# A change to a kernel

A Trainium2 kernel in raw Bass. Each change is traced through the code before it is run; then its result is given, and at the end why.

## The inputs

From the reference program:

~~~python
D_MODEL = 1024
BATCH = 1
SEQ = 1024
DEPTH = 2
DEC_BATCH = 8
DEC_SEQ = 16
PAST_LEN = 2048
CHUNK = 64
N_MIXERS = 2
N_CONV_LAYERS = (DEPTH + 1) // 2
N_HGRN_LAYERS = DEPTH // 2
CONV_K = 31
HG_HEADS = 8
HG_DK = D_MODEL // HG_HEADS
HG_DV = D_MODEL // HG_HEADS
HG_BLOCK = 16
D_FF = 2816
FFN_K = 3
EPS = 1e-6
kernel_name = 'hybrid_conformer_hgrn2_stream_step'
_drawn_inputs = setup_inputs
def setup_inputs(seed: int = 0) -> dict:
    key = jax.random.key(seed)
    ks = iter(jax.random.split(key, 32))
    def nrm(shape, scale):
        return jax.random.normal(next(ks), shape, jnp.float32) * scale
    D, F = D_MODEL, D_FF
    NC, NH = N_CONV_LAYERS, N_HGRN_LAYERS
    return {
        'x_prompt': nrm((BATCH, SEQ, D), 1.0),
        'x_sample': nrm((DEC_BATCH, DEC_SEQ, D), 1.0),
        'cache_conv': nrm((NC, DEC_BATCH, CONV_K - 1, D), 0.5),
        'state_hgrn': nrm((NH, DEC_BATCH, HG_HEADS, HG_DK, HG_DV), 0.5),
        'cache_ffn': nrm((DEPTH, DEC_BATCH, FFN_K - 1, 2 * F), 1.0),
        'norm_mix_w': 1.0 + nrm((DEPTH, D), 0.02),
        'norm_ffn_w': 1.0 + nrm((DEPTH, D), 0.02),
        'norm_final_w': 1.0 + nrm((D,), 0.02),
        'cv_w_pw1': nrm((NC, D, 2 * D), D ** -0.5),
        'cv_b_pw1': nrm((NC, 2 * D), 0.02),
        'cv_w_dw': nrm((NC, CONV_K, D), CONV_K ** -0.5),
        'cv_b_dw': nrm((NC, D), 0.02),
        'cv_ln_g': 1.0 + nrm((NC, D), 0.02),
        'cv_ln_b': nrm((NC, D), 0.02),
        'cv_w_pw2': nrm((NC, D, D), D ** -0.5),
        'cv_b_pw2': nrm((NC, D), 0.02),
        'hg_w_in': nrm((NH, D, 4 * D), D ** -0.5),
        'hg_lb_logits': nrm((NH, D), 0.5),
        'hg_norm_w': 1.0 + nrm((NH, D), 0.02),
        'hg_w_o': nrm((NH, D, D), D ** -0.5),
        'ff_w_up': nrm((DEPTH, D, 2 * F), D ** -0.5),
        'ff_b_up': nrm((DEPTH, 2 * F), 0.02),
        'ff_w_dw': nrm((DEPTH, FFN_K, 2 * F), FFN_K ** -0.5),
        'ff_b_dw': nrm((DEPTH, 2 * F), 0.02),
        'ff_w_down': nrm((DEPTH, F, D), F ** -0.5),
        'ff_b_down': nrm((DEPTH, D), 0.02),
    }
def setup_inputs(seed=0):
    import zlib
    import numpy as np
    out = dict(_drawn_inputs(seed))
    spreads = {}
    factors = {'norm_final_w': 8.2,
     'cv_ln_g': 2.974,
     'cv_ln_b': 3.327,
     'hg_norm_w': 22.359,
     'cv_b_pw2': 2.715,
     'ff_b_dw': 3.55,
     'ff_b_down': 2.781}
    for name, (base, spread) in spreads.items():
        noise = np.random.default_rng([zlib.crc32(name.encode()), seed]).standard_normal(out[name].shape)
        drawn = base * np.exp(spread * noise) if base else spread * noise
        out[name] = __import__('jax').numpy.asarray(drawn.astype(out[name].dtype))
    for name, factor in factors.items():
        out[name] = (out[name] * factor).astype(out[name].dtype)
    return out
~~~

## The kernel

This version passes the check below. Parts that the changes do not touch are left out, as marked.

~~~python
from contextlib import ExitStack
import concourse.bass as bass
from concourse import mybir
ALU = mybir.AluOpType
ACT = mybir.ActivationFunctionType
F32 = mybir.dt.float32
F32R = mybir.dt.float32r
U8 = mybir.dt.uint8
P = 128
D = 1024
SEQ = 1024
NB, NS = 8, 16
T = SEQ + NB * NS
KD = D // P
# ... lines 15 to 20 left out
FT = FF // P
FGROUPS = FT // 2
HEADS = 8
EPS = 1e-6
NCH = 3
COLS = SEQ // BLK + NB
BANK_GROUPS = 12
CW = T // NCH
# ... lines 29 to 31 left out
HALF, SUB = T // 2, T // 4
PAIRS = KD // 2
PRODUCTS = 7
RING = 6
RING_AT = (4, 1, 3, 5, 0, 2)
# ... lines 37 to 42 left out
U_PW2 = U_PW1 + 2 * KD
U_F0 = U_PW2 + KD
U_HG = U_F0 + FFN_UNITS
U_WO = U_HG + HG_BIGS
U_F1 = U_WO + KD
# ... lines 48 to 57 left out
T_F0 = T_PW2 + KD
T_HG = T_F0 + FFN_TILES
T_F1 = T_HG + KD
# ... lines 61 to 97 left out
def up_stored(layer, i, half):
    at = 0 if i == 0 and half == 0 else 6 * (i // 2) + (2 * (i % 2) + 1 if half else 2 if i % 2 else -2)
    return (D_F1 if layer else D_F0) + at
# ... lines 101 to 115 left out
class Count:
    def __init__(self, sem):
        self.sem, self.n, self.i, self.per = sem, 0, 0, 0
    def inc(self, ins):
        self.n += 1
        return ins.then_inc(self.sem, 1)
    def now(self):
        return self.n + self.i * self.per if self.per else self.n
    def enter(self, i, per):
        self.i, self.per, self.start = i, per, self.n
    def leave(self, times):
        assert self.n - self.start == self.per, (self.n - self.start, self.per)
        self.n = self.start + self.per * times
        self.i = self.per = 0
def build(nc, d_w, d_x, d_par, d_taps, d_ffp, d_fhist, d_chist, d_state, d_const, d_mask,
          o_y, o_convp, o_convs, o_hgp, o_hgs, o_ffn):
    with ExitStack() as ctx:
        def sb(name, shape, dt=F32):
            return ctx.enter_context(nc.sbuf_tensor(name, shape, dt))
        def sem(name):
            return ctx.enter_context(nc.semaphore(name))
        RSTD = sb("RSTD", [P, T])
        PAR = sb("PAR", [P, NPAR, KD])
        CONST = sb("CONST", [P, 2 * P + NB])
        IDENT = CONST[:, 0:P]
        ONES = CONST[:, P:2 * P]
        ROWM = CONST[:, 2 * P:2 * P + NB]
        NEG_MEAN = sb("NEG_MEAN", [P, P])[:]
        SMALL = sb("SMALL", [P, 3 + 2 * KD + TCH])
        EPSC = SMALL[:, 0:1]
# ... lines 146 to 150 left out
        ARENA_F = 17664
        XB_LOW = 6 * 4 * HALF + 2 * HALF
        def over(name, at, shape, dt=F32):
            with ExitStack() as here:
                if at:
                    here.enter_context(nc.sbuf_tensor(name + "_at", [P, at], F32))
                return here.enter_context(nc.sbuf_tensor(name, shape, dt))
        X_AT, XH_AT, W_AT = 0, KD * T, 3 * KD * T
        HGA_AT = W_AT + 6 * 1024
# ... lines 160 to 168 left out
        OPS = over("OPS", W_AT, [P, RING, 1024], F32R)
        RAW = [over("RAW0", XH_AT + RAW0_AT, [P, 2, 1024]), over("RAW1", X_AT + 4 * T, [P, 2, 1024])]
        U = over("U", XH_AT + U_AT, [P, 2, 2 + SEQ + NB * (2 + NS)])
        C = over("C", X_AT + KD * T - 2 * (SEQ + NB * (2 + NS)), [P, 2, SEQ + NB * (2 + NS)])
# ... lines 173 to 178 stand in the diff
        WRAW = sb("WRAW", [P, 2, 1024])
        WH = sb("WH", [P, 2, 1024], F32R)
        WL = sb("WL", [P, 2, 1024], F32R)
        HGA = sb("HGA", [P, ARENA_F])
        at = [0]
# ... lines 184 to 202 left out
        at[0] = squares_at
        CSQ = cut(3, T, of=HGA)
        CACC = WT_FLAT[:, 2 * BLK * SW:2 * BLK * SW + T]
        at[0] = 4 * T
# ... lines 207 to 213 left out
        at[0] = 3 * T
        DIAG = cut(T)
        at[0] = XB_LOW
        FFP = cut(2 * FT, 5)
        NEGB = cut(2 * FT)
        CB = cut(2 * FT)
        at[0] = 2 * (ARENA_F // 2) - 2 * T
        assert XB_LOW + 7 * 2 * FT <= at[0]
        FHIST = HGA[:, at[0]:at[0] + 4 * FT * NB].rearrange("p (a b) -> p a b", a=2 * FT)
        UOUT = HGA[:, at[0] + T:at[0] + T + 2 * FT * (2 + 2 * NB)].rearrange("p (a b) -> p a b", a=2 * FT)
        SQ_IN, ACC_IN = cut(1, T), cut(T)
        at[0] = 10 * T
        SQ = cut(2, T)
        ACC = cut(T)
        at[0] = 0
# ... lines 229 to 236 left out
        KT = cut(TCH, P, of=HGA)
        SC = cut(TCH, P, of=HGA)
        OSQ = cut(TCH, P, of=HGA)
        SIN = cut(NB, P, of=HGA)
# ... lines 241 to 246 stand in the diff
        IN_X = {(T4, 1): 0, (T1, 2): 1, (B22, 2): 2, (NT2, 2): 3}
        XL_AT = KD * T
        IN_XH = {(NT3, 2): (XL_AT, 1), (T4, 2): (XL_AT + T, 2), (B11, 2): (XL_AT + 2 * T, 3),
                 (B21, 2): (XL_AT + 3 * T, 4), (T1, 3): (FREE_AT, 4), (B11, 3): (XL_AT + 4 * T, 5),
# ... lines 251 to 266 left out
            return xb(s, p, True)[:, 1, :]
        def half(m, h):
            return X[:, m, h * HALF:(h + 1) * HALF]
# ... lines 270 to 276 stand in the diff
        OPENS = (0, 1, 3)
        def region(i, s):
# ... lines 279 to 292 stand in the diff
        def low_no(layer, s, p):
            return layer * len(LOWS) + LOWS.index((s, p)) + 1
        def sum_no(layer, s, p):
            return layer * len(SUMS) + SUMS.index((s, p)) + 1
        BANKS = ctx.enter_context(nc.psum_tensor("BANKS", [P, 8, 512], F32))
        PS, MB = BANKS[:, 0:2 * NCH, :], BANKS[:, 2 * NCH:8, :]
# ... lines 299 to 306 left out
        def big_place(what, h):
            p = 1 if (what, h) == ("Q", 0) else 0
            return PS[:, p * NCH:(p + 1) * NCH, 0:CW]
# ... lines 310 to 318 stand in the diff
        def part_chunks(l, part):
            if part == "A":
                return 0, A_CHUNKS
# ... lines 322 to 336 left out
        w_split = sem("w_split")
        ps_full = sem("ps_full")
        ps_free = [sem("ps_free0"), sem("ps_free1")]
        mb_full = sem("mb_full")
        mb_free = sem("mb_free")
# ... lines 342 to 364 left out
        sq_add = sem("sq_add")
# ... lines 366 to 373 left out
        var_full, root_rdy, spread_full = sem("var_full"), sem("root_rdy"), sem("spread_full")
# ... lines 375 to 381 left out
        g_rdy = sem("g_rdy")
        g_hi = sem("g_hi")
        g_lo = sem("g_lo")
# ... lines 385 to 390 stand in the diff
        res_kept = [sem(f"res_kept{p}") for p in range(PAIRS)]
        x_back = [sem(f"x_back{m}") for m in range(KD)]
        a_rdy, v_done = sem("a_rdy"), sem("v_done")
        hist_ld, g_kept, g_in = sem("hist_ld"), sem("g_kept"), sem("g_in")
# ... lines 395 to 410 left out
        def third(k):
            return slice(k * CW, (k + 1) * CW)
        def lin(i, per, c):
            return i * per + c if per else c
        def full(eng, n, i=0, per=0):
            eng.wait_ge(ps_full, lin(i, per, n + 1))
        def emptied(eng, n, i=0, per=0):
            eng.wait_ge(ps_free[n % 2], lin(i, per // 2, n // 2 + 1))
        def full_small(eng, what, h):
            eng.wait_ge(s_full, small_no(what, h) + 1)
        def emptied_small(eng, what, h):
            eng.wait_ge(s_free[small_place(what)], small_rank(what, h) + 1)
        def full_big(eng, what, h):
            eng.wait_ge(a_full, big_no(what, h) + 1)
        def emptied_big(eng, what, h):
            eng.wait_ge(a_free, big_no(what, h) + 1)
        def unit_tile(u):
# ... lines 428 to 431 left out
            if u < U_F0:
                return T_PW2 + u - U_PW2
            if u < U_HG:
                return ffn(u - U_F0, T_F0)
            if u < U_F1:
# ... lines 437 to 442 stand in the diff
                for t in range(2):
                    taps = bass.AP(WPD.tensor, (c * P + q * BLK) * WPAD + (1 - t) * BLK,
                                   [[1, BLK], [WPAD, BLK], [1, BLK]])
                    eng.dma_start(WT[own, :, t, own], taps).then_inc(wt_in, 16)
        block = ctx.enter_context(nc.Block())
        @block.sync
        def _(sp):
            def load(u, s):
                sp.dma_start(WRAW[:, s, :], d_w[u]).then_inc(raw_ld[s], 16)
            sp.dma_start(X[:, 0, :], d_x[0]).then_inc(x_in[0], 16)
            load(0, 0)
            for m in range(1, KD):
                sp.dma_start(X[:, m, :], d_x[m]).then_inc(x_in[m], 16)
                if m == 3:
# ... lines 457 to 471 stand in the diff
                def x_again(m):
                    sp.wait_ge(res_kept[m // 2], 32 * (layer + 1))
# ... lines 474 to 488 stand in the diff
                x_again(5)
                done(T1)
                x_again(6)
                done(NT3)
                down_load(1)
                x_again(7)
# ... lines 495 to 500 stand in the diff
            sp.wait_ge(wp_rdy, 1)
            sp.dma_start(WPD.rearrange("c p m -> p c m"), WP).then_inc(wp_out, 16)
            sp.wait_ge(wp_out, 16)
            sp.wait_ge(wt_zero, 1)
            blocks(sp, TOEPLITZ[0])
# ... lines 506 to 511 stand in the diff
                sp.wait_ge(w_split, u - 1)
                sp.dma_start(WRAW[:, u % 2, :], d_w[STORED[big]]).then_inc(raw_ld[u % 2], 16)
            for m in range(KD):
                u, cols = U_WO + m, slice(m * P, (m + 1) * P)
                sp.wait_ge(w_split, u - 1)
                of_heads = WRAW[:, u % 2, :].rearrange("p (h c) -> p h c", h=HEADS)
                sp.dma_start(of_heads[:, 0:HEADS - 1, :],
# ... lines 519 to 524 stand in the diff
                    sp.wait_ge(y_rdy, (KD - Y_POOL) * c + m - Y_POOL + 1)
                    sp.dma_start(o_y[m, :, third(c)], X[:, m, third(c)]).then_inc(outs, 16)
        @block.gpsimd
        def _(pool):
            def split(u, used=None):
# ... lines 530 to 541 left out
                nc.gpsimd.tensor_tensor(WL[:, s, :], WRAW[:, s, :], WH[:, s, :].bitcast(F32),
                                        ALU.subtract).then_inc(w_split, 1)
            def square(q0, m, sq=SQ, acc=ACC):
                pool.wait_ge(sq_rdy, q0 + m + 1)
                a = sq[:, m % sq.shape[1], :]
                if m == 0:
                    nc.gpsimd.tensor_copy(acc, a).then_inc(sq_add, 1)
                else:
# ... lines 550 to 556 stand in the diff
                    pool.wait_ge(op_lo, PRODUCTS * gi + 4)
                elif gi:
                    pool.wait_ge(op_lo, PRODUCTS * gi - 1)
# ... lines 560 to 583 stand in the diff
                up_low(i, layer, NT3, tmp(1))
                up_low(i, layer, B22, tmp(0))
# ... lines 586 to 594 stand in the diff
                pool.wait_ge(g_hi, layer * FGROUPS + 1)
                pool.wait_ge(up_done, PRODUCTS * (layer * FT + FT - 1) + NT2 + 1)
                nc.gpsimd.tensor_tensor(GHL[0][:, 1], GR[:], GHL[0][:, 0].bitcast(F32), ALU.subtract).then_inc(g_lo, 1)
                split(u0, used=(PRODUCTS * FT * (layer + 1) - 3, up_done))
# ... lines 599 to 604 stand in the diff
            split(1)
            pool.wait_ge(sq_add, Q_N0 + KD)
# ... lines 607 to 613 left out
            pool.wait_ge(mb_full, M_N0 + NCH)
# ... lines 615 to 617 left out
            for k in range(1, EARLY):
# ... lines 619 to 624 left out
                nc.gpsimd.tensor_tensor(MSUM, MSUM, X[:, k, :], ALU.add).then_inc(msum, 1)
# ... lines 626 to 628 left out
            for p in range(NCH * KD // 2):
                pool.wait_ge(ysq_rdy, 2 * p + 2)
                nc.gpsimd.tensor_tensor(LSQ[:, 2 * p, :], LSQ[:, 2 * p, :], LSQ[:, 2 * p + 1, :], ALU.add
                                        ).then_inc(pair_rdy, 1)
            for c in range(NCH):
# ... lines 634 to 641 stand in the diff
            for m in range(KD - 3):
                square(Q_HG, m)
            split(U_HG + 1)
            for m in range(KD - 3, KD):
# ... lines 646 to 653 stand in the diff
                square(Q_FIN, m)
            pool.wait_ge(x_scaled, Y_POOL)
# ... lines 656 to 661 left out
        def _(pe):
# ... lines 663 to 680 left out
            def big(n, u, i=0, per_n=0, per_u=0, lows=None, hand_over=False, between=None):
                pe.wait_ge(w_split, lin(i, per_u, u + 1))
# ... lines 683 to 688 left out
                product(n, parts, lows, hand_over, between).then_inc(ps_full, 1)
            def stats(m0, q0, acc=ACC):
                pe.wait_ge(sq_add, q0 + KD)
                for c in range(NCH):
                    if m0 + c >= 2:
                        pe.wait_ge(mb_free, m0 + c - 1)
                    nc.tensor.matmul(MB[:, (m0 + c) % 2, 0:CW], ONES, acc[:, third(c)],
                                     start=True, stop=True).then_inc(mb_full, 1)
            def ffn(layer, t0, u0, m0, q0, last=None):
                def product_part(i, s, pairs):
                    r = PRODUCTS * (layer * FT + i) + s
                    w, out = op(r), region(i, s)
                    for p in pairs:
# ... lines 702 to 704 left out
                        for q, (a, b) in enumerate(((0, 0), (0, 1), (1, 0))):
                            for c in range(2):
                                cols = slice(c * SUB, (c + 1) * SUB)
                                ins = nc.tensor.matmul(out[:, cols], w[:, a, p, :], x[:, b, cols],
                                                       start=s in OPENS and p == 0 and q == 0,
                                                       stop=p == PAIRS - 1 and q == 2, skip_group_check=True)
                    if p == PAIRS - 1:
# ... lines 712 to 718 stand in the diff
                        elif i == 1:
                            pe.wait_ge(mb_free, m0 + NCH)
                        else:
                            pe.wait_ge(read_v, 4 * (gi - 1))
                    elif s == B21:
                        if i == 0:
                            emptied(pe, t0 - 1)
                        else:
                            pe.wait_ge(read_v, 4 * (gi - 1) + 1)
                    elif s == NT2:
                        pe.wait_ge(read_a, 3 * gi + 1)
# ... lines 730 to 737 stand in the diff
                        pe.wait_ge(read_a, 3 * gi + 3)
                    else:
                        pe.wait_ge(read_v, 4 * gi + 2)
                every = range(PAIRS)
                for s in range(PRODUCTS):
                    ready(0, s)
                    product_part(0, s, every)
# ... lines 745 to 752 stand in the diff
                        ready(i, s)
                        product_part(i, s, every)
                pe.wait_ge(read_v, 4 * FT * (layer + 1) - 1)
                for j in range(FGROUPS):
                    pe.wait_ge(g_lo, layer * FGROUPS + j + 1)
                    for m in range(KD):
                        n, v = t0 + KD * j + m, u0 + 2 * j + m // 4
                        if m % 4 == 0:
                            pe.wait_ge(w_split, v + 1)
# ... lines 762 to 804 left out
            def first_unit():
# ... lines 806 to 811 left out
                for k in range(KD + 1):
# ... lines 813 to 815 left out
                    if k == 1:
                        pe.wait_ge(w_split, 1)
# ... lines 818 to 843 left out
                big(pw1_tile("V", c), U_PW1 + 2 * c + 1, between=with_conv(c - 1) if c - 1 in TOEPLITZ else None)
# ... lines 845 to 947 left out
                            ins = nc.tensor.matmul(big_place("V", 0)[:, c, :], w, x[:, k, third(c)],
                                                   start=(k == 0 and q == 0), stop=(k == KD - 1 and q == 2))
# ... lines 950 to 1021 left out
                    nc.tensor.matmul(chunk("O", c), VT[:, c, :], SC[:, c, :], start=True, stop=c in (0, PCH))
                    if 0 < c < PCH:
                        nc.tensor.matmul(chunk("O", c), ST[:, c - 1, :], q[:, c * P:(c + 1) * P],
                                         start=False, stop=True)
                for b in range(NB):
                    a = PCH * P + b * NS
                    ins = nc.tensor.matmul(chunk("O", PCH)[:, b * NS:(b + 1) * NS], SIN[:, b, :],
                                           q[:, a:a + NS], start=False, stop=True, skip_group_check=True)
                ins.then_inc(s_full, 1)
            def sums(h):
# ... lines 1032 to 1229 left out
        def _(act):
# ... lines 1231 to 1351 left out
            for c in range(NCH):
                for k in range(KD):
                    act.wait_ge(yn_rdy, KD * c + k + 1)
                    x = X[:, k, third(c)]
                    A(x, x, ACT.Silu, bias=PAR[:, C_LNB, k:k + 1], scale=PAR[:, C_LNG, k:k + 1]).then_inc(ln_out, 1)
# ... lines 1357 to 1364 left out
            def ffn(layer, t0, m0, q0, gain, late):
                def keep(m):
                    act.dma_start(XKEPT[m], X[:, m, :]).then_inc(res_kept[m // 2], 16)
                def square(m):
                    if m:
                        act.wait_ge(sq_add, q0 + m)
                    A(SQ_IN[:, 0, :], X[:, m, :], ACT.Square).then_inc(sq_rdy, 1)
                def freed(s, p):
                    if (s, p) == (B22, 2):
                        act.wait_ge(xb_lo, low_no(layer, T4, 1))
                        act.wait_ge(res_kept[1], 32 * (layer + 1))
                    elif (s, p) in IN_XH:
                        k = IN_XH[s, p][1]
                        full(act, t0 - 1) if k == KD else act.wait_ge(x_used, late + k)
# ... lines 1379 to 1382 left out
                def high(s, p):
                    freed(s, p)
                    out, g = xb(s, p)[:, 0, :], PAR[:, gain, 2 * p:2 * p + 1]
                    if s == B11:
                        ins = A(out, half(2 * p, 0), ACT.Identity, scale=g)
                    elif s == B21:
                        ins = A(out, half(2 * p + 1, 0), ACT.Identity, scale=PAR[:, gain, 2 * p + 1:2 * p + 2])
                    elif s == B22:
                        act.wait_ge(xb_y, layer * PAIRS + p + 1)
                        ins = A(out, whole(s, p), ACT.Identity)
                    else:
                        act.wait_ge(xb_sum, sum_no(layer, s, p))
# ... lines 1395 to 1412 stand in the diff
                        act.wait_ge(op_sum, 4 * gi + n)
                        source = tmp(t)
                    A(op(r)[:, 0], source, ACT.Copy).then_inc(op_hi, 1)
                xf = x_final(t0)
                xf(0)
                act.dma_start(FFP, d_ffp[layer]).then_inc(fpar_in, 16)
# ... lines 1419 to 1424 stand in the diff
                    xf(2 * p + 1)
                    keep(2 * p + 1)
                    square(2 * p + 1)
                    high(B21, p)
                    scaled(p)
                    for s in (NT2, T1, NT3, B22, T4):
                        high(s, p)
                for m in (4, 5):
# ... lines 1433 to 1438 stand in the diff
                xf(6)
                keep(6)
                square(6)
# ... lines 1442 to 1465 stand in the diff
                    A(U[:, half, 2:2 + HALF], region(i, s), ACT.Copy).then_inc(read_a, 1)
                def second_half(i, s, half):
                    A(U[:, half, 2 + HALF:2 + SEQ], region(i, s)[:, 0:SEQ - HALF], ACT.Copy)
                    A(streams(half), region(i, s)[:, SEQ - HALF:].rearrange("p (b s) -> p b s", b=NB), ACT.Copy
                      ).then_inc(read_a, 1)
                def tap(i, half):
                    gi, at = layer * FT + i, 2 * i + half
                    if half:
                        act.wait_ge(read_v, 4 * gi + 4)
                    else:
                        act.wait_ge(a_rdy, gi + 1)
                    if gi:
                        act.wait_ge(g_rdy, gi)
                        if half == 0:
                            act.wait_ge(g_kept, 32 * gi)
                    A(C[:, half, :], U[:, half, 2:EXT], ACT.Identity, bias=CB[:, at:at + 1],
                      scale=FFP[:, at, FW2:FW2 + 1]).then_inc(tap_done, 1)
                    bias = FFP[:, at, FBU:FBU + 1]
# ... lines 1484 to 1494 left out
                def done(i, s):
                    act.wait_ge(up_done, PRODUCTS * (layer * FT + i) + s + 1)
                def load_gates(j):
                    act.dma_start(GR[:], GKEPT[layer, 2 * j:2 * j + 2].rearrange("g p t -> p g t")).then_inc(g_in, 16)
# ... lines 1499 to 1506 left out
                for i in range(FT):
                    gi = layer * FT + i
# ... lines 1509 to 1516 left out
                    done(i, B11)
                    if gi:
# ... lines 1519 to 1537 stand in the diff
                        gates_high(0)
                    done(i, T1)
                    if gi:
                        act.wait_ge(v_done, gi)
                    second_half(i, T1, 1)
                    if i:
                        spill(i - 1)
                    if i < FT - 1:
                        for s in range(2, RING):
                            cast(i + 1, s)
                act.wait_ge(g_lo, layer * FGROUPS + 1)
                load_gates(1)
# ... lines 1550 to 1553 left out
                act.wait_ge(av, ac.now())
# ... lines 1555 to 1576 left out
            def tokens(what, h, dst):
# ... lines 1578 to 1584 left out
            def root(h):
                full_small(act, "SUM", h)
                if h == HEADS - 1:
                    stream_root()
                A(flat(OSQ)[:, 0:SEQ], small("SUM"), ACT.Sqrt, bias=EPSC, scale=1.0 / P
                  ).then_inc(s_free[small_place("SUM")], 1)
# ... lines 1591 to 1598 left out
            def output_of(h):
                full_small(act, "O", h)
                act.wait_ge(norm_rdy, h)
                A(flat(OSQ), small("O"), ACT.Square).then_inc(osq_rdy, 1)
                if h == 0:
                    act.wait_ge(kept, 16 * KD)
                A(X[:, h, :], small("O"), ACT.Copy).then_inc(s_free[small_place("O")], 1)
# ... lines 1606 to 1693 left out
        def _(dve):
# ... lines 1695 to 1752 left out
            def glu_of(c):
                xc, x_str, glu, g_str = glu_parts(c)
                g_new, s_new, n = glu[:, HIST:HIST + SEQ], g_str[:, :, HIST:HIST + NS], pw1_tile("V", c)
# ... lines 1756 to 1762 left out
                bias = PAR[:, C_BA, c:c + 1]
# ... lines 1764 to 1767 left out
            SUMS = MB.rearrange("p b w -> p (b w)")
# ... lines 1769 to 1898 left out
            def add(n, m, bias=None, i=0, per=0):
# ... lines 1900 to 1906 left out
            def operands(layer, t0, gain, late, finish):
                def g(m):
                    return PAR[:, gain, m:m + 1]
                def freed(s, p):
                    if (s, p) in IN_X:
                        dve.wait_ge(res_kept[IN_X[s, p] // 2], 32 * (layer + 1))
                    elif (s, p) in IN_XH:
                        k = IN_XH[s, p][1]
                        full(dve, t0 - 1) if k == KD else dve.wait_ge(x_used, late + k)
                def summed(s, p):
                    freed(s, p)
                    if s != T1:
                        dve.wait_ge(xb_sum, sum_no(layer, NT2 if s == T4 else T1, p))
                    if s in (NT2, NT3):
                        dve.wait_ge(xb_y, layer * PAIRS + p + 1)
                    out = whole(s, p)
                    if s == T1:
                        emptied(dve, t0 - KD + 2 * p)
                        ins = V.tensor_tensor(out, half(2 * p, 1), half(2 * p, 0), ALU.subtract)
                    elif s == T4:
                        ins = V.scalar_tensor_tensor(out=out, in0=half(2 * p + 1, 0), scalar=g(2 * p + 1),
                                                     in1=whole(NT2, p), op0=ALU.mult, op1=ALU.add)
                    else:
                        ins = V.scalar_tensor_tensor(out=out, in0=whole(T1, p) if s == NT2 else half(2 * p, 1),
                                                     scalar=g(2 * p), in1=whole(B22, p),
                                                     op0=ALU.mult, op1=ALU.subtract)
                    ins.then_inc(xb_sum, 1)
                def lower(s, p):
                    dve.wait_ge(xb_hi, high_no(layer, s, p))
                    out, high = xb(s, p)[:, 1, :], xb(s, p)[:, 0, :].bitcast(F32)
                    if s in (B11, B21, T1):
                        m = 2 * p + (s == B21)
                        source = whole(T1, p) if s == T1 else half(m, 0)
                        ins = V.scalar_tensor_tensor(out=out, in0=source, scalar=g(m), in1=high,
                                                     op0=ALU.mult, op1=ALU.subtract)
                    else:
                        ins = V.tensor_tensor(out, whole(s, p), high, ALU.subtract)
                    ins.then_inc(xb_lo, 1)
                def tables():
# ... lines 1946 to 1954 left out
                    dc.inc(V.tensor_tensor(CB, CB, col(FBD), ALU.add))
                    dc.inc(V.tensor_scalar(NEGB, col(FBU), -1.0, None, ALU.mult))
# ... lines 1957 to 1962 stand in the diff
                    summed(NT2, p)
                    summed(NT3, p)
                    summed(T4, p)
# ... lines 1966 to 1979 left out
                for s in (T4, B21):
                    lower(s, 2)
                lower(B11, 3)
# ... lines 1983 to 1991 stand in the diff
                add(T_PW2 + m, m, C_BPW2)
            operands(0, T_F0, C_FFN0, 0, finish_pw2)
            def ffn(layer, t0, m0, bias, hand_over):
                def tables():
                    dve.wait_ge(hist_ld, 16 * (layer + 1))
                    V.tensor_tensor(FHIST, FHIST, FFP[:, :, FBU:FBU + 1].broadcast_to([P, 2 * FT, 2 * NB]),
# ... lines 1998 to 2006 stand in the diff
                    return U[:, half, 2 + SEQ:].rearrange("p (b s) -> p b s", b=NB)
                R_STREAMS = RSTD[:, SEQ:T].rearrange("p (b s) -> p b s", b=NB)
                def done(i, s):
                    dve.wait_ge(up_done, PRODUCTS * (layer * FT + i) + s + 1)
# ... lines 2011 to 2020 left out
                def a_first(i):
                    done(i, B21)
                    dve.wait_ge(read_a, 3 * (layer * FT + i) + 1)
                    V.tensor_tensor(prompt(0, 0, HALF), region(i, B21), prompt(0, 0, HALF), ALU.add).then_inc(read_v, 1)
# ... lines 2025 to 2039 left out
                def v_first(i):
                    done(i, T4)
                    V.tensor_tensor(prompt(1, 0, HALF), region(i, T4), RSTD[:, 0:HALF], ALU.mult).then_inc(read_v, 1)
# ... lines 2043 to 2208 left out
            def picks(l, part, h):
# ... lines 2210 to 2215 left out
                to = SC[:, c0:c1, :].rearrange("p c (g f m) -> p c g f m", f=4, m=m)
# ... lines 2217 to 2500 left out
~~~

## The check

Each version is built for the chip and then run in the instruction-level simulator with its race detector on. The run must end, and the outputs must be finite and agree with the reference within bounds. A version can fail by a data race, a semaphore race, a deadlock, NaN or inf, wrong values, a read of memory that it has not written, or a refusal by the build. The simulator fills memory that was never written with NaN and refuses most reads of bytes that still belong to an earlier tile. The race detector takes semaphore waits and drains, with what follows from them, as order. Queue order serves between TensorE's matmuls and transposes, except in the row-tile case below; on another engine it does not order a compute instruction's write after an earlier compute instruction's read, whatever the distance. It also counts as data races, when nothing orders them, two engines on one PSUM bank and 32-partition quadrant, reads included; two matmuls from different row tiles of one tiling mode into one bank and quadrant; and two Pool instructions in which different Q7 cores both read or both write the same 16 partitions, the cores being counted from each operand's start partition. A wait on an engine's compute instruction covers its earlier compute instructions. Most reads of SBUF or PSUM bytes last written under another tensor's name are refused, padding included.

## Change 1, to the kernel above

~~~diff
--- before.py
+++ after.py
@@ -173,6 +173,7 @@
         GR = over("GR", HGA_AT, [P, 2, T])
         GHL = [over("GHL0", HGA_AT + 2 * T, [P, 2, 2, T], F32R), over("GHL1", HGA_AT + 6 * T, [P, 2, 2, T], F32R)]
         FDIAG = over("FDIAG", HGA_AT, [P, T])
+        PRE_OUT = [over(f"PRE{o}", HGA_AT + (7 + 2 * o) * T, [P, 1024], F32R) for o in range(2)]
         X = sb("X", [P, KD, T])
         XH = sb("XH", [P, KD, T], F32R)
         XL = sb("XL", [P, KD, T], F32R)
@@ -241,6 +242,8 @@
         ST = cut(PCH, P, of=HGA)
         VM = cut(NB, P, of=HGA)
         MASK = cut(LEVELS * P // 4, of=HGA).bitcast(U8).rearrange("p (l c) -> p l c", l=LEVELS)
+        PRE_RAW = [HGA[:, (2 * a + 1) * T:(2 * a + 1) * T + 1024] for a in range(2)]
+        OPKEPT = nc.dram_tensor("ops_kept", [2, PRODUCTS, P, 1024], F32, kind="Internal").ap()
         XKEPT = nc.dram_tensor("x_kept", [KD, P, T], F32, kind="Internal").ap()
         GKEPT = nc.dram_tensor("g_kept", [2, FT, P, T], F32, kind="Internal").ap()
         T1, NT2, NT3, B11, B21, B22, T4 = 3, 2, 4, 0, 1, 5, 6
@@ -270,7 +273,17 @@
         def op(r):
             return OPS[:, RING_AT[r % (PRODUCTS * FT) % RING], :].rearrange("p (h k c) -> p h k c", h=2, k=PAIRS)
         def raw(i, a, b):
-            return RAW[i % 2][:, a, :].rearrange("p (k h c) -> p h k c", h=2, c=P)[:, b]
+            return RAW[(i + 1) % 2][:, a, :].rearrange("p (k h c) -> p h k c", h=2, c=P)[:, b]
+        def raw_no(layer, i):
+            return layer * (FT // 2 - (1 - i % 2)) + (i + 1) // 2
+        def row_no(layer, i):
+            return layer * (FT - 1) + i - 1
+        def pre_raw(a, b):
+            return PRE_RAW[a].rearrange("p (k h c) -> p h k c", h=2, c=P)[:, b]
+        def pre_out(n):
+            return PRE_OUT[n % 2][:].rearrange("p (h k c) -> p h k c", h=2, k=PAIRS)
+        PRE_ORDER = (B11, B21, T4, T1, NT3, NT2, B22)
+        PRE_SPLIT = 4
         def tmp(t):
             return TMP[:, t, :].rearrange("p (k c) -> p k c", k=PAIRS)
         REGION = ((0, 6), (4, 4), (0, 6), (2, 2), (0, 6), (2, 2), (0, 6))
@@ -279,14 +292,14 @@
             at = REGION[s][i % 2] * 512 + REGION_AT
             return FLAT[:, at:at + HALF]
         HIGHS = [(s, p) for p in range(2) for s in (B11, B21, NT2, T1, NT3, B22, T4)]
-        HIGHS += [(T1, 2), (NT2, 2), (B22, 2), (NT3, 2), (B11, 2), (T4, 2), (B21, 2), (B11, 3)]
-        HIGHS += [(B21, 3), (T1, 3), (NT2, 3), (NT3, 3), (T4, 3), (B22, 3)]
+        HIGHS += [(T1, 2), (NT2, 2), (B22, 2), (NT3, 2), (B11, 2), (T4, 2), (B21, 2), (B11, 3), (T1, 3)]
+        HIGHS += [(B21, 3), (NT2, 3), (NT3, 3), (T4, 3), (B22, 3)]
         LOWS = [(s, p) for p in range(2) for s in (B11, B21, NT2, T1, NT3, B22, T4)]
         LOWS += [(T1, 2), (NT2, 2), (NT3, 2), (B22, 2), (B11, 2), (T4, 2), (B21, 2), (B11, 3)]
         LOWS += [(B21, 3), (NT2, 3), (T1, 3), (NT3, 3), (B22, 3), (T4, 3)]
         LAST_LOW = (T4, 3)
         SUMS = [(s, p) for p in range(2) for s in (T1, NT2, NT3, T4)]
-        SUMS += [(T1, 2), (NT2, 2), (NT3, 2), (T4, 2), (T1, 3), (NT2, 3), (NT3, 3), (T4, 3)]
+        SUMS += [(T1, 2), (NT2, 2), (NT3, 2), (T4, 2), (T1, 3), (NT2, 3), (T4, 3), (NT3, 3)]
         assert len(set(HIGHS)) == len(set(LOWS)) == PRODUCTS * PAIRS == len(HIGHS) == len(LOWS) and len(set(SUMS)) == 16
         def high_no(layer, s, p):
             return layer * len(HIGHS) + HIGHS.index((s, p)) + 1
@@ -310,9 +323,9 @@
         def small(what):
             p = small_place(what)
             return FLAT[:, SMALL_AT[p]:SMALL_AT[p] + (SEQ if p else T)]
-        SUM_ORDER = (2, 0, 1)
-        def sums_of(c):
-            return BANKS[:, 2, 0:CW] if c == 2 else MB[:, c, 0:CW]
+        ROOTS = ((6, 0, 0, 512), (7, 0, 512, 1024), (5, HALF // 2, 1024, T))
+        def sums_of(bank, at, a, b):
+            return BANKS[:, bank, at:at + b - a]
         STREAM_SUMS = FLAT[:, SMALL_AT[0] + T:SMALL_AT[0] + T + P]
         def chunk(what, c):
             return small(what)[:, c * P:(c + 1) * P]
@@ -385,6 +398,8 @@
         a_full, a_free = sem("a_full"), sem("a_free")
         bank_read = sem("bank_read")
         up_raw = [sem("up_raw0"), sem("up_raw1")]
+        pre_in, pre_own, pre_rdy, pre_kept = sem("pre_in"), sem("pre_own"), sem("pre_rdy"), [sem("pre_kept0"), sem("pre_kept1")]
+        op_in = [sem(f"op_in{s}") for s in range(PRODUCTS)]
         op_sum, op_hi, op_lo = sem("op_sum"), sem("op_hi"), sem("op_lo")
         xb_y, xb_sum, xb_hi, xb_lo = sem("xb_y"), sem("xb_sum"), sem("xb_hi"), sem("xb_lo")
         up_done, read_a, read_v = sem("up_done"), sem("read_a"), sem("read_v")
@@ -437,6 +452,9 @@
                 assert u >= U_WO, u
                 return T_HG + u - U_WO
             return ffn(u - U_F1, T_F1)
+        def prepared(eng, layer):
+            for o in range(2):
+                eng.wait_ge(pre_kept[o], 16 * ((PRODUCTS + 1 - o) // 2) * (layer + 1))
         def blocks(eng, c):
             for q in range(4):
                 own = slice(q * BLK, (q + 1) * BLK)
@@ -457,15 +475,19 @@
                     load(1, 1)
             def ffn(layer, u0):
                 def up_load(i):
-                    if i == 0:
+                    if i == 1:
                         sp.wait_ge(x_used, layer * (KD - 1) + 2)
-                    elif i == 1:
+                    elif i == 2:
                         sp.wait_ge(xb_lo, low_no(layer, *LAST_LOW))
                         sp.wait_ge(res_kept[2], 32 * (layer + 1))
                     else:
-                        sp.wait_ge(op_lo, PRODUCTS * (layer * FT + i - 1))
+                        sp.wait_ge(op_lo, PRODUCTS * (row_no(layer, i) - 1))
+                    slot = (i + 1) % 2
                     for a in range(2):
-                        sp.dma_start(RAW[i % 2][:, a, :], d_w[up_stored(layer, i, a)]).then_inc(up_raw[i % 2], 16)
+                        sp.dma_start(RAW[slot][:, a, :], d_w[up_stored(layer, i, a)]).then_inc(up_raw[slot], 16)
+                def op_load(s):
+                    out = OPS[:, RING_AT[s % RING], :].bitcast(F32)
+                    sp.dma_start(out, OPKEPT[layer, s]).then_inc(op_in[s], 16)
                 def down_load(x):
                     u = u0 + x
                     sp.dma_start(WRAW[:, u % 2, :], d_w[down_stored(layer, x)]).then_inc(raw_ld[u % 2], 16)
@@ -474,15 +496,29 @@
                     sp.dma_start(regained(m), XKEPT[m]).then_inc(x_back[m], 16)
                 def done(s):
                     sp.wait_ge(up_done, PRODUCTS * (layer * FT + FT - 1) + s + 1)
-                for i in range(FT):
+                t0 = T_F1 if layer else T_F0
+                prepared(sp, layer)
+                sp.wait_ge(w_split, u0)
+                op_load(B21)
+                op_load(NT3)
+                full(sp, t0 - 2)
+                op_load(B11)
+                op_load(B22)
+                up_load(1)
+                full(sp, t0 - 1)
+                op_load(NT2)
+                op_load(T1)
+                sp.wait_ge(up_done, PRODUCTS * layer * FT + B11 + 1)
+                op_load(T4)
+                for i in range(2, FT):
                     up_load(i)
-                sp.wait_ge(op_lo, PRODUCTS * (layer * FT + FT - 1))
-                x_again(0)
                 done(B11)
                 x_again(1)
                 x_again(2)
                 done(B21)
                 down_load(0)
+                sp.wait_ge(op_lo, PRODUCTS * row_no(layer, FT))
+                x_again(0)
                 x_again(3)
                 x_again(4)
                 done(NT2)
@@ -495,6 +531,13 @@
                 for x in range(2, FFN_UNITS):
                     sp.wait_ge(w_split, u0 + x - 1)
                     down_load(x)
+            def pre_load(layer):
+                for a in range(2):
+                    sp.dma_start(PRE_RAW[a], d_w[up_stored(layer, 0, a)]).then_inc(pre_in, 16)
+            def pre_keep(layer, n0, n1):
+                for n in range(n0, n1):
+                    sp.wait_ge(pre_rdy, PRODUCTS * layer + n + 1)
+                    sp.dma_start(OPKEPT[layer, PRE_ORDER[n]], PRE_OUT[n % 2][:].bitcast(F32)).then_inc(pre_kept[n % 2], 16)
             for u in range(2, 4):
                 sp.wait_ge(w_split, u - 1)
                 load(u, u % 2)
@@ -506,6 +549,12 @@
             for u in range(4, U_F0):
                 sp.wait_ge(w_split, u - 1)
                 load(u, u % 2)
+                if u == U_PW2 + 3:
+                    sp.wait_ge(spread_full, NCH)
+                    pre_load(0)
+                    pre_keep(0, 0, PRE_SPLIT)
+                elif u == U_PW2 + 4:
+                    pre_keep(0, PRE_SPLIT, PRODUCTS)
             ffn(0, U_F0)
             for a, big in enumerate(BIGS):
                 u = U_HG + a
@@ -519,6 +568,13 @@
                              d_w[W_OF_HEAD0:W_OF_HEAD0 + W_STEP * (HEADS - 2) + 1:W_STEP, :, cols]
                              .rearrange("h p c -> p h c")).then_inc(raw_ld[u % 2], 16)
                 sp.dma_start(of_heads[:, HEADS - 1, :], d_w[D_F1 - 1, :, cols]).then_inc(raw_ld[u % 2], 16)
+                if m == 2:
+                    full_small(sp, "O", HEADS - 1)
+                    pre_load(1)
+                elif m == 3:
+                    pre_keep(1, 0, PRE_SPLIT)
+                elif m == 4:
+                    pre_keep(1, PRE_SPLIT, PRODUCTS)
             ffn(1, U_F1)
             for c in range(NCH):
                 for m in range(Y_POOL, KD):
@@ -550,7 +606,7 @@
                     pool.wait_ge(sq_add, q0 + m)
                     nc.gpsimd.tensor_tensor(acc, acc, a, ALU.add).then_inc(sq_add, 1)
             def up_sum(i, layer, n, out, a, b, how):
-                gi = layer * FT + i
+                gi = row_no(layer, i)
                 if n:
                     pool.wait_ge(op_sum, 4 * gi + n)
                 if n >= 2:
@@ -560,24 +616,20 @@
                 nc.gpsimd.tensor_tensor(tmp(out), a, b, how).then_inc(op_sum, 1)
             def up_low(i, layer, s, source):
                 r = PRODUCTS * (layer * FT + i) + s
-                pool.wait_ge(op_hi, r + 1)
+                pool.wait_ge(op_hi, PRODUCTS * row_no(layer, i) + s + 1)
                 nc.gpsimd.tensor_tensor(op(r)[:, 1], source, op(r)[:, 0].bitcast(F32), ALU.subtract).then_inc(op_lo, 1)
             def up_first(i, layer):
                 for s, b in ((B11, 0), (B21, 1)):
                     up_low(i, layer, s, raw(i, 0, b))
             def up_one(i, layer, t0):
-                gi = layer * FT + i
-                pool.wait_ge(up_raw[i % 2], 32 * (gi // 2 + 1))
-                if i == 0:
+                pool.wait_ge(up_raw[(i + 1) % 2], 32 * raw_no(layer, i))
+                if i == 1:
                     pool.wait_ge(x_used, layer * (KD - 1) + 3)
                 up_sum(i, layer, 0, 0, raw(i, 1, 0), raw(i, 1, 1), ALU.add)
                 up_sum(i, layer, 1, 1, raw(i, 0, 0), tmp(0), ALU.subtract)
-                if i:
-                    up_first(i, layer)
-            def up_rest(i, layer, between=None):
+                up_first(i, layer)
+            def up_rest(i, layer):
                 up_low(i, layer, NT2, tmp(1))
-                if between is not None:
-                    between()
                 up_low(i, layer, T1, tmp(0))
                 up_sum(i, layer, 2, 0, raw(i, 0, 1), tmp(1), ALU.add)
                 up_sum(i, layer, 3, 1, raw(i, 1, 0), raw(i, 0, 0), ALU.subtract)
@@ -586,9 +638,7 @@
                 up_low(i, layer, T4, raw(i, 1, 1))
             def ffn(layer, u0, t0, q0):
                 square(q0, KD - 2, SQ_IN, ACC_IN)
-                up_first(0, layer)
-                up_one(0, layer, t0)
-                up_rest(0, layer, lambda: square(q0, KD - 1, SQ_IN, ACC_IN))
+                square(q0, KD - 1, SQ_IN, ACC_IN)
                 for i in range(1, FT):
                     up_one(i, layer, t0)
                     up_rest(i, layer)
@@ -599,6 +649,30 @@
                 split(u0 + 1, used=(PRODUCTS * FT * (layer + 1), up_done))
                 for u in range(u0 + 2, u0 + FFN_UNITS):
                     split(u)
+            po = Count(pre_own)
+            def prepare(layer, n0, n1):
+                sums = {T1: ((1, 1), (1, 0), ALU.add), NT3: ((1, 0), (0, 0), ALU.subtract),
+                        NT2: ((0, 0), (1, 1), ALU.subtract), B22: ((0, 1), (0, 0), ALU.add)}
+                source = {B11: (0, 0), B21: (0, 1), T4: (1, 1)}
+                if n0 == 0:
+                    pool.wait_ge(pre_in, 32 * (layer + 1))
+                for n in range(n0, n1):
+                    s = PRE_ORDER[n]
+                    if s in sums:
+                        to, other, how = sums[s]
+                        if n:
+                            pool.wait_ge(pre_rdy, PRODUCTS * layer + n)
+                        po.inc(nc.gpsimd.tensor_tensor(pre_raw(*to), pre_raw(*to), pre_raw(*other), how))
+                        pool.wait_ge(pre_own, po.now())
+                    else:
+                        to = source[s]
+                    of_buffer = layer * ((PRODUCTS + 1 - n % 2) // 2) + n // 2
+                    if of_buffer:
+                        pool.wait_ge(pre_kept[n % 2], 16 * of_buffer)
+                    po.inc(nc.gpsimd.tensor_copy(pre_out(n)[:, 0], pre_raw(*to)))
+                    pool.wait_ge(pre_own, po.now())
+                    nc.gpsimd.tensor_tensor(pre_out(n)[:, 1], pre_raw(*to), pre_out(n)[:, 0].bitcast(F32), ALU.subtract
+                                            ).then_inc(pre_rdy, 1)
             half = 2 * BLK * SW
             nc.gpsimd.memset(WT_FLAT[:, 0:half], 0.0)
             split(0)
@@ -634,8 +708,11 @@
                 for k in range(1, KD, 2):
                     pool.wait_ge(ln_out, KD * c + k + 1)
                     nc.gpsimd.tensor_copy(XH[:, k, third(c)], X[:, k, third(c)]).then_inc(ln_hi_pool, 1)
+            prepare(0, 0, PRE_SPLIT)
             for m in range(KD - 2):
                 split(U_PW2 + 2 + m)
+                if m == 0:
+                    prepare(0, PRE_SPLIT, PRODUCTS)
                 square(Q_F0, m, SQ_IN, ACC_IN)
             ffn(0, U_F0, T_F0, Q_F0)
             split(U_HG)
@@ -646,8 +723,11 @@
                 square(Q_HG, m)
             for u in range(U_HG + 2, U_WO + 2):
                 split(u)
+            prepare(1, 0, PRE_SPLIT)
             for m in range(KD - 2):
                 split(U_WO + 2 + m)
+                if m == 0:
+                    prepare(1, PRE_SPLIT, PRODUCTS)
                 square(Q_F1, m, SQ_IN, ACC_IN)
             ffn(1, U_F1, T_F1, Q_F1)
             for m in range(KD - 2):
@@ -712,7 +792,10 @@
                         ins.then_inc(up_done, 1)
                 def ready(i, s):
                     gi = layer * FT + i
-                    pe.wait_ge(op_lo, PRODUCTS * gi + s + 1)
+                    if i:
+                        pe.wait_ge(op_lo, PRODUCTS * row_no(layer, i) + s + 1)
+                    else:
+                        pe.wait_ge(op_in[s], 16 * (layer + 1))
                     if s == B11:
                         if i == 0:
                             emptied(pe, t0 - 2)
@@ -730,8 +813,6 @@
                     elif s == T1:
                         if i:
                             pe.wait_ge(read_v, 4 * (gi - 1) + 3)
-                        else:
-                            pe.wait_ge(mb_free, m0 + 1)
                     elif s == NT3:
                         pe.wait_ge(read_a, 3 * gi + 2)
                     elif s == B22:
@@ -745,8 +826,8 @@
                     if s == NT2:
                         pe.wait_ge(sq_add, q0 + KD)
                         pe.wait_ge(mb_free, m0)
-                        for c in SUM_ORDER:
-                            nc.tensor.matmul(sums_of(c), ONES, ACC_IN[:, third(c)], start=True, stop=True
+                        for bank, at, a, b in ROOTS:
+                            nc.tensor.matmul(sums_of(bank, at, a, b), ONES, ACC_IN[:, a:b], start=True, stop=True
                                              ).then_inc(mb_full, 1)
                 for i in range(1, FT):
                     for s in range(PRODUCTS):
@@ -1395,18 +1476,11 @@
                         ins = A(out, whole(s, p), ACT.Identity, scale=g) if s == T1 else A(out, whole(s, p), ACT.Identity)
                     ins.then_inc(xb_hi, 1)
                 def cast(i, s):
-                    gi = layer * FT + i
-                    r = PRODUCTS * gi + s
-                    if i == 0 and s < RING:
-                        act.wait_ge(w_split, U_F1 if layer else U_F0)
-                        if s in (0, 5):
-                            full(act, t0 - 2)
-                        elif s in (2, 3):
-                            full(act, t0 - 1)
-                    else:
-                        act.wait_ge(up_done, r - RING + 1)
+                    gi = row_no(layer, i)
+                    r = PRODUCTS * (layer * FT + i) + s
+                    act.wait_ge(up_done, r - RING + 1)
                     if s in (B11, B21, T4):
-                        act.wait_ge(up_raw[i % 2], 32 * (gi // 2 + 1))
+                        act.wait_ge(up_raw[(i + 1) % 2], 32 * raw_no(layer, i))
                         source = raw(i, 1, 1) if s == T4 else raw(i, 0, s)
                     else:
                         n, t = {NT2: (2, 1), T1: (1, 0), NT3: (4, 1), B22: (3, 0)}[s]
@@ -1419,6 +1493,7 @@
                 for p in range(2):
                     if p:
                         xf(2)
+                        prepared(act, layer)
                     keep(2 * p)
                     square(2 * p)
                     high(B11, p)
@@ -1433,6 +1508,7 @@
                     xf(m)
                     keep(m)
                     square(m)
+                A(RSTD[:, 0:1], EPSC, ACT.Sqrt)
                 scaled(2)
                 for s in (T1, NT2, B22):
                     high(s, 2)
@@ -1442,24 +1518,22 @@
                 for s in (NT3, B11, T4, B21):
                     high(s, 2)
                 high(B11, 3)
-                cast(0, 0)
-                cast(0, 1)
+                high(T1, 3)
                 xf(7)
                 scaled(3)
                 high(B21, 3)
                 square(7)
-                cast(0, 2)
-                cast(0, 3)
-                for s in (T1, NT2, NT3, T4, B22):
-                    high(s, 3)
-                keep(7)
-                A(RSTD[:, 0:1], EPSC, ACT.Sqrt)
-                act.wait_ge(sq_add, q0 + KD)
-                act.dma_start(FHIST, d_fhist[layer]).then_inc(hist_ld, 16)
+                high(NT2, 3)
+                def rest_of_highs():
+                    for s in (NT3, T4, B22):
+                        high(s, 3)
+                    keep(7)
+                    act.wait_ge(sq_add, q0 + KD)
+                    act.dma_start(FHIST, d_fhist[layer]).then_inc(hist_ld, 16)
                 def roots():
-                    for n, c in enumerate(SUM_ORDER):
+                    for n, (bank, at, a, b) in enumerate(ROOTS):
                         act.wait_ge(mb_full, m0 + n + 1)
-                        A(RSTD[:, third(c)], sums_of(c), ACT.Sqrt, bias=EPSC, scale=1.0 / D).then_inc(mb_free, 1)
+                        A(RSTD[:, a:b], sums_of(bank, at, a, b), ACT.Sqrt, bias=EPSC, scale=1.0 / D).then_inc(mb_free, 1)
                 def streams(half):
                     return U[:, half, 2 + SEQ:].rearrange("p (b s) -> p b s", b=NB)[:, :, 2:]
                 def first_half(i, s, half):
@@ -1519,19 +1593,19 @@
                         act.wait_ge(ca_done, gi)
                     first_half(i, B11, 0)
                     if i == 0:
-                        for s in (4, 5):
-                            cast(0, s)
-                    cast(i, 6)
-                    if i:
+                        rest_of_highs()
+                    else:
+                        cast(i, 6)
                         silu(i - 1)
-                    if i < FT - 1:
+                    if i == FT - 1:
+                        load_gates(0)
+                    elif i:
                         cast(i + 1, 0)
-                    else:
-                        load_gates(0)
                     done(i, NT2)
                     second_half(i, NT2, 0)
                     if i == 0:
                         roots()
+                        cast(1, 0)
                     if i < FT - 1:
                         cast(i + 1, 1)
                     else:
@@ -1957,6 +2031,8 @@
                 for p in range(2):
                     finish(2 * p)
                     finish(2 * p + 1)
+                    if p:
+                        prepared(dve, layer)
                     summed(T1, p)
                     lower(B11, p)
                     lower(B21, p)
@@ -1983,9 +2059,10 @@
                 finish(7)
                 summed(NT2, 3)
                 lower(B21, 3)
+                summed(T4, 3)
+                lower(NT2, 3)
                 summed(NT3, 3)
-                summed(T4, 3)
-                for s in (NT2, T1, NT3, B22, T4):
+                for s in (T1, NT3, B22, T4):
                     lower(s, 3)
             def finish_pw2(m):
                 dve.wait_ge(x_in[m], 32)
@@ -1998,9 +2075,9 @@
                                     ALU.subtract).then_inc(tab_rdy, 1)
                     dve.wait_ge(tab_rdy, layer + 1)
                 def roots():
-                    for n, c in enumerate(SUM_ORDER):
+                    for n, (bank, at, a, b) in enumerate(ROOTS):
                         dve.wait_ge(mb_free, m0 + n + 1)
-                        dc.inc(V.reciprocal(RSTD[:, third(c)], RSTD[:, third(c)]))
+                        dc.inc(V.reciprocal(RSTD[:, a:b], RSTD[:, a:b]))
                 def prompt(half, a=0, b=SEQ):
                     return U[:, half, 2 + a:2 + b]
                 def streams(half):
~~~

### Trace

Step 1. Hunks in order.
- 173: PRE_OUT names PRE0 and PRE1, at HGA 7T and 9T, 1024 words each.
- 241: PRE_RAW, views of HGA at T and 3T; OPKEPT in DRAM.
- 270: `raw` swaps RAW slots; `raw_no`, `row_no`, PRE_ORDER.
- 279: HIGHS and SUMS reordered in pair 3.
- 310: ROOTS replaces SUM_ORDER; the sums go to banks 6, 7 and 5.
- 385: semaphores pre_*, op_in[0..6].
- 437, 457, 474, 495, 506, 519: SP waits for prepared rows, loads ring operands for i=0, starts raw loads at i=1, moves `x_again(0)`, keeps rows.
- 550 to 646: Pool drops i=0 from the up path and gains `prepare`.
- 712: PE i=0 waits op_in; T1 loses `mb_free, m0 + 1`. 745: the sums use ROOTS.
- 1395 to 1519: Act loses casts for i=0, moves the root warm-up and the last highs, reads ROOTS.
- 1957 to 1998: DVE waits `prepared` at p=1, reorders pair 3, reciprocals by ROOTS.

Step 2. PRE_ORDER buffers. n=0,2,4,6 use buffer 0 and n=1,3,5 use buffer 1. `of_buffer` in layer 0 is n//2, in layer 1 it is 4+n//2 or 3+n//2. For layer 1, n=6, Pool waits pre_kept[0] ≥ 16*7, which is four of layer 0 plus n=0,2,4. `prepared` asks 64 and 48 times (layer+1). These agree.

Step 3. In-place sums. T1 makes a11+a10 in (1,1) after T4 has used (1,1). NT3 makes a10-a00 in (1,0). NT2 makes a00-T1 in (0,0), then B22 makes a01-NT2 in (0,1), matching the former path, where tmp(1)=a00-tmp(0) and B22 uses a01-tmp(1). The former `up_sum` 2 adds `raw(i, 0, 1)` and tmp(1), so NT2's tmp(1) is a00-T1, and B22's is a01+that. `prepare` has ADD for B22, so it is a01+NT2 as well; the word "minus" just above is corrected. Values agree. Each dependent Pool instruction waits pre_own or pre_rdy.

Step 4. Can SP and Pool block each other? In layer 0, SP at u=U_PW2+3 waits spread_full, loads, then keeps n=0..3 while Pool runs `prepare(0, 0, PRE_SPLIT)`. At U_PW2+4 it waits `w_split` U_PW2+3, met by Pool's split(U_PW2+2), which precedes the second `prepare`. n=6 needs the keep of n=4, issued there. Layer 1 has the same shape with m=2,3,4. No cycle.

Step 5. Are the HGA bytes free? DIAG is at 3T, and the spread count suggests PE has finished with it. SQ_IN begins at 15360, far from 9T+1024. The `xb` layout is left out, as are the HGRN cuts before KT, so overlap with OSQ in layer 1 cannot be fixed from print. The `prepared` waits at p=1 fit pair 0 at even T and pair 1 at odd T, though that stays unproved.

Step 6. Ring loads. RING_AT puts B11 in WL[0], B21 in WRAW[1], NT2 in WH[1], T1 in WL[1], NT3 in WRAW[0], B22 in WH[0]. `w_split, u0` frees WRAW; `full(sp, t0 - 2)` and `full(sp, t0 - 1)` free the rest; T4 reuses slot 0 after `up_done ... B11 + 1`. Reads and writes use the name OPS. Each op_in[s] has one DMA per layer, so 16*(layer+1) is unambiguous.

Step 7. Counts. `raw_no`: slot 0 holds i=1,3..21, eleven loads; slot 1 holds i=2..20, ten; layer 1 offsets are 11 and 10. `row_no` gives 21 rows, 147 op_lo a layer. `cast(1, 0)` has r=7, waits up_done 2, and slot 1 was last read by product 1. Cast order stays s=0..6 per row: (1,0) and (1,1) after NT2, 2..5 after T1, (1,6) in trip 1. The last trip: `row_no(layer, FT)`=21 gives 147 before `x_again(0)`, covering RAW0's final user, i=21. The mapping `regained` for m=1,2 is left out.

Step 8. Pair 3 order. Act issues B11, T1, B21, NT2, then NT3, T4, B22, as HIGHS lists. DVE sums T1, NT2, T4, NT3, as SUMS lists. The late highs come after `first_half(0, B11)`, which needs only B11's operands; NT2's low is issued before NT3's sum. No hang appears.

Step 9. ROOTS against PSUM. Bank 5 takes columns 288 to 416. Region B21 is `(4, 4)` at 4*512+REGION_AT, 576 words. REGION_AT is not printed, but 576 words cannot lie inside one 512-word bank, so with a nonnegative offset below 512 the region occupies banks 4 and 5; the choice of HALF//2=288 as the free column fits 288 words there. Bytes are therefore disjoint, yet the bank and all four quadrants are shared.

Who reads bank 5 around then? DVE, in `a_first(0)`: `done(i, B21)`, `read_a` ≥ 1, then `region(i, B21)` is added, incrementing read_v.

Who writes it? PE, after product NT2 of i=0, with `ONES, ACC_IN[:, a:b]` into bank 5. What orders that after DVE's read? PE's waits since product B21 are op_in[NT2], `read_a, 3 * gi + 1`, the operand waits, `sq_add, q0 + KD` and `mb_free, m0`. read_a 1 comes from Act's `first_half(0, B11)`, itself a predecessor of `a_first(0)`, not a successor. sq_add is Pool after Act's square(7), issued before that; the mb_free value is from before the FFN. op_in comes from SP, which waited on `full(sp, t0 - 1)`. The operand waits are left out, but NT2's DVE operand work is issued in `operands`, before the call of `ffn`.

The first PE wait on read_v for B21's region is at i=1: `read_v, 4 * (gi - 1) + 1`. So the matmul in bank 5 may run beside DVE's read. The old sums avoided it: banks 6, 7 and 2, with T1 at bank 2 held by `mb_free, m0 + 1`.

Step 10. Does Act's read close anything? `roots()` reads bank 5 after mb_full m0+3 and after `second_half(0, NT2, 0)`; neither printed wait covers `a_first(0)`, so Act and DVE also meet there unordered. The Trainium skill's PSUM page says that any two of TensorE, ScalarE and VectorE on one bank and quadrant collide even at disjoint columns. Banks 6 and 7 are guarded: B11 at i=1 waits `mb_free, m0 + NCH`. Has_written clearing in bank 5 does no harm, since B21 has closed.

Step 11. The other suspicions close or hang on unseen layouts. The unguarded bank is reached in layer 0's first FFN group whatever those layouts are. A detector that goes by semaphore order should name PE's write (or Act's read) in bank 5 against DVE's read of B21. The forecast is a data race; the remaining doubt is an ordering in the omitted lines.

Verdict before the run: it fails with a data race (chance of passing: 24 in 100).

### Result

The version failed with a data race.

~~~text
PsumBankConflict: PSUM bank conflict (core 0): DVE READ(BANKS) and the earlier PE WRITE(BANKS) both use PSUM bank 5, partitions 0-31, and nothing orders them: the earlier instruction is PE instruction #2208 and engine DVE is only synchronized with PE instructions through #2181.
Prior Instruction I-4967 :  PE Matmult out=[dt.float32@BANKS_set+2848:[[4096, 128], [1, 128]]] in=[dt.float32@HGA_set+17536:[[17664, 128], [1, 128]], dt.float32@CONST_set+128:[[264, 128], [1, 128]]] start_tensor_calc=True stop_tensor_calc=True tile_size=(128, 128) tile_position=(0, 0)  update:S[mb_full]++1
Current Instruction I-24480 : DVE TensorTensor wait:S[read_a]>=1 out=[dt.float32@U_set+2:[[2340, 128], [1, 576]]] in=[dt.float32@BANKS_set+2272:[[4096, 128], [1, 576]], dt.float32@U_set+2:[[2340, 128], [1, 576]]] op=AluOpType.add  update:S[read_v]++1
~~~

## Trying a fix

Step 9 found this: the write at +2848 (bank 5, column 288) is the third ROOTS matmul, #2208, and the DVE read at +2272 is `a_first(0)`. PE must wait for that read's `read_v` increment before writing bank 5; this also orders the later Act read.

~~~diff
--- before.py
+++ after.py
@@ -828,4 +828,6 @@
                         pe.wait_ge(mb_free, m0)
                         for bank, at, a, b in ROOTS:
+                            if bank == 5:
+                                pe.wait_ge(read_v, 4 * layer * FT + 1)
                             nc.tensor.matmul(sums_of(bank, at, a, b), ONES, ACC_IN[:, a:b], start=True, stop=True
                                              ).then_inc(mb_full, 1)
~~~

The count is the first `read_v` of either layer, the value B21 at i=1 already uses. DVE reaches `a_first(0)` synchronized only through #2181, so it has not waited on the sums first, and the new wait should close no cycle: the late highs precede Act's `roots`. Banks 6 and 7 are guarded. The remaining risk is a hidden fault in layer 1, in the HGA overlap of PRE0 and PRE1, or in left-out waits on reciprocal counts. Chance of passing: 77 in 100.

The patched version passed the check.

The run confirms that waiting for `read_v` before the bank 5 matmul removes the race and that the simulator finds no deadlock; the patched version was not run on a chip. The patch cures the fault and keeps the whole change. It gives up the overlap of DVE's B21 add with PE's third sum and, since PE works in order, with the products T1, NT3 and B22 of trip 0; T4 waits for `read_v, 4 * gi + 2` in any case. The new hunks passed together, none alone.

## Why change 1 failed

The deciding rule is in the check's text: two engines on one bank and quadrant are a data race when nothing orders them; the skill's PSUM page adds that on the chip two engines there at once collide, even at disjoint columns. Before the change the sums went to banks 6, 7 and 2, which region B21 of trip 0 never touches, and T1's product in bank 2 waited for `mb_free, m0 + 1`. A chip would be harmed whenever the two accesses overlap in time (not run).

The trace in hindsight. The forecast before the run was right, by the right cause, found in step 9.

Step 3 is false at "B22 makes a01-NT2": `B22: ((0, 1), (0, 0), ALU.add)` makes a01+NT2, as the same step then says. Its "B22 uses a01-tmp(1)" of the former path is false in the same way: `up_sum` 2 adds.

Step 9 assumed an offset below 512 for `REGION_AT`; the message gives 2272-2048 = 224. Step 10's second pair, Act's read of bank 5 against the same DVE read, was not run in isolation; in the patched version it is ordered through PE's wait and `mb_full`.

Step 5 rested on left-out `xb` and HGRN layouts and a guess about the spread count. The patched version leaves those lines as they were and passes the check.

To carry over. When a small PSUM result is moved into the unused columns of a bank, list every engine that reads or writes any column of that bank in the same 32-partition quadrants, and find what orders each pair of accesses by different engines; disjoint columns are not enough.
